# A change to a kernel

A Trainium2 kernel in Tile. Each change is traced through the code before it is run; then its result is given, and at the end why.

## The reference

~~~python
import math
import jax, jax.numpy as jnp
from jax import lax
import numpy as np
D_MODEL = 1024
BATCH = 1
SEQ = 256
DEPTH = 2
N_MIXERS = 2
N_HEADS = 16
HEAD_DIM = D_MODEL // N_HEADS
BLOCK_Q = 128
POOL_WINDOWS = (2, 4, 8, 16)
N_POOL_GROUPS = len(POOL_WINDOWS)
POOL_GROUP = D_MODEL // N_POOL_GROUPS
D_FF = 2816
PLE_DIM = 256
EPS = 1e-6
kernel_name = "hybrid_stickbreak_pool_macaron"
def rms_norm(x, g):
    xf = x.astype(jnp.float32)
    y = xf * lax.rsqrt(jnp.mean(xf * xf, axis=-1, keepdims=True) + EPS)
    return (y * g.astype(jnp.float32)).astype(x.dtype)
def swiglu(h, w_gu, w_down):
    gate, up = jnp.split(h @ w_gu, 2, axis=-1)
    return (jax.nn.silu(gate) * up) @ w_down
def stick_breaking_attention(h, w_qkv, q_gain, k_gain, w_o):
    B, S, _ = h.shape
    q, k, v = jnp.split(h @ w_qkv, 3, axis=-1)
    q = rms_norm(q.reshape(B, S, N_HEADS, HEAD_DIM), q_gain)
    k = rms_norm(k.reshape(B, S, N_HEADS, HEAD_DIM), k_gain)
    v = v.reshape(B, S, N_HEADS, HEAD_DIM)
    q, k, v = (t.transpose(0, 2, 1, 3) for t in (q, k, v))
    scale = 1.0 / math.sqrt(HEAD_DIM)
    outs = []
    for blk in range(S // BLOCK_Q):
        t0 = blk * BLOCK_Q
        t1 = t0 + BLOCK_Q
        qb = q[:, :, t0:t1]
        kb = k[:, :, :t1]
        vb = v[:, :, :t1]
        z = jnp.einsum('bhqd,bhkd->bhqk', qb, kb).astype(jnp.float32) * scale
        qpos = t0 + jnp.arange(BLOCK_Q)
        kpos = jnp.arange(t1)
        causal = kpos[None, :] < qpos[:, None]
        log_stay = jnp.where(causal, jax.nn.log_sigmoid(-z), 0.0)
        log_after = lax.cumsum(log_stay, axis=3, reverse=True) - log_stay
        weights = jnp.where(causal, jnp.exp(jax.nn.log_sigmoid(z) + log_after), 0.0)
        outs.append(jnp.einsum('bhqk,bhkd->bhqd', weights.astype(vb.dtype), vb))
    o = jnp.concatenate(outs, axis=2)
    o = o.transpose(0, 2, 1, 3).reshape(B, S, D_MODEL)
    return o @ w_o
def multiscale_pool_mixer(h, w_in, w_grp, scale):
    B, S, _ = h.shape
    u = (h @ w_in).reshape(B, S, N_POOL_GROUPS, POOL_GROUP)
    uf = u.astype(jnp.float32)
    c = jnp.cumsum(uf, axis=1)
    pos = jnp.arange(S)
    outs = []
    for gi, w in enumerate(POOL_WINDOWS):
        cg = c[:, :, gi]
        cpad = jnp.pad(cg, ((0, 0), (w, 0), (0, 0)))
        wsum = cpad[:, w:] - cpad[:, :S]
        cnt = jnp.minimum(pos + 1, w).astype(jnp.float32)
        outs.append(wsum / cnt[None, :, None] - uf[:, :, gi])
    pooled = jnp.stack(outs, axis=2).astype(h.dtype)
    y = jnp.einsum('bsgc,gcd->bsgd', pooled, w_grp).reshape(B, S, D_MODEL)
    return y * scale
def setup_inputs(seed: int = 0) -> dict:
    key = jax.random.key(seed)
    ks = iter(jax.random.split(key, 32))
    n_a = (DEPTH + 1) // 2
    n_b = DEPTH // 2
    f32 = jnp.float32
    def w(shape, fan_in):
        return jax.random.normal(next(ks), shape, f32) * fan_in ** -0.5
    def gain(shape):
        return 1.0 + 0.05 * jax.random.normal(next(ks), shape, f32)
    return {
        "x": jax.random.normal(next(ks), (BATCH, SEQ, D_MODEL), f32),
        "p": jax.random.normal(next(ks), (DEPTH, BATCH, SEQ, PLE_DIM), f32),
        "norm_ffn1": gain((DEPTH, D_MODEL)),
        "w_ffn1_gu": w((DEPTH, D_MODEL, 2 * D_FF), D_MODEL),
        "w_ffn1_down": w((DEPTH, D_FF, D_MODEL), D_FF),
        "norm_mix": gain((DEPTH, D_MODEL)),
        "w_qkv": w((n_a, D_MODEL, 3 * D_MODEL), D_MODEL),
        "q_norm": gain((n_a, HEAD_DIM)),
        "k_norm": gain((n_a, HEAD_DIM)),
        "w_o": w((n_a, D_MODEL, D_MODEL), D_MODEL),
        "w_pool_in": w((n_b, D_MODEL, D_MODEL), D_MODEL),
        "w_pool_grp": w((n_b, N_POOL_GROUPS, POOL_GROUP, POOL_GROUP), POOL_GROUP),
        "pool_scale": gain((n_b, D_MODEL)),
        "norm_ffn2": gain((DEPTH, D_MODEL)),
        "w_ffn2_gu": w((DEPTH, D_MODEL, 2 * D_FF), D_MODEL),
        "w_ffn2_down": w((DEPTH, D_FF, D_MODEL), D_FF),
        "norm_ple": gain((DEPTH, D_MODEL)),
        "w_ple_gate": w((DEPTH, D_MODEL, D_MODEL), D_MODEL),
        "w_ple_proj": w((DEPTH, PLE_DIM, D_MODEL), PLE_DIM),
    }
def reference(x, p, norm_ffn1, w_ffn1_gu, w_ffn1_down, norm_mix, w_qkv, q_norm,
              k_norm, w_o, w_pool_in, w_pool_grp, pool_scale, norm_ffn2,
              w_ffn2_gu, w_ffn2_down, norm_ple, w_ple_gate, w_ple_proj):
    for i in range(DEPTH):
        x = x + 0.5 * swiglu(rms_norm(x, norm_ffn1[i]), w_ffn1_gu[i], w_ffn1_down[i])
        h = rms_norm(x, norm_mix[i])
        j = i // N_MIXERS
        if i % N_MIXERS == 0:
            mix = stick_breaking_attention(h, w_qkv[j], q_norm[j], k_norm[j], w_o[j])
        else:
            mix = multiscale_pool_mixer(h, w_pool_in[j], w_pool_grp[j], pool_scale[j])
        x = x + mix
        x = x + 0.5 * swiglu(rms_norm(x, norm_ffn2[i]), w_ffn2_gu[i], w_ffn2_down[i])
        gate = jax.nn.sigmoid(rms_norm(x, norm_ple[i]) @ w_ple_gate[i])
        x = x + gate * (p[i] @ w_ple_proj[i])
    return x
_drawn_inputs = setup_inputs
def setup_inputs(seed=0):
    import zlib
    import numpy as np
    out = dict(_drawn_inputs(seed))
    spreads = {}
    factors = {'q_norm': 4.678,
     'k_norm': 5.097,
     'norm_ffn2': 2.755,
     'norm_ple': 24.031,
     'pool_scale': 3.589}
    for name, (base, spread) in spreads.items():
        noise = np.random.default_rng([zlib.crc32(name.encode()), seed]).standard_normal(out[name].shape)
        drawn = base * np.exp(spread * noise) if base else spread * noise
        out[name] = __import__('jax').numpy.asarray(drawn.astype(out[name].dtype))
    for name, factor in factors.items():
        out[name] = (out[name] * factor).astype(out[name].dtype)
    return out
~~~

## The kernel

This version passes the check below.

~~~python
from contextlib import ExitStack, nullcontext
import numpy as np
import concourse.bacc as bacc
import concourse.bass as bass
import concourse.tile as tile
from concourse import mybir
from concourse._compat import with_exitstack
from concourse.bass_utils import run_bass_kernel_spmd
F32 = mybir.dt.float32
F32R = mybir.dt.float32r
AF = mybir.ActivationFunctionType
ALU = mybir.AluOpType
P = 128
D = 1024
S = 256
DEPTH = 2
NC = D // P
DFF = 2816
NFF = DFF // P
NPAIR = 8
EPS = 1e-6
MASKED = -float(2.0**100)
UNIT = 16 * P
WINDOWS = (2, 4, 8, 16)
PAD = 16
G_NORM = 0
G_POOL = 64
G_QK = 72
G_COLS = 74
UNITS_FFN = NFF + NFF // 2
UNITS_PLE = 5
UNITS = (2 * UNITS_FFN + UNITS_PLE) * DEPTH + 16 + 5
@with_exitstack
def trunk(ctx: ExitStack, tc: tile.TileContext, xT, pT, gains, wts, outT):
    nc = tc.nc
    PSUM = bass.MemoryType.PSUM
    const = ctx.enter_context(tc.tile_pool(name="const", bufs=1))
    wpool = ctx.enter_context(tc.tile_pool(name="wpool", bufs=3))
    act = ctx.enter_context(tc.tile_pool(name="act", bufs=1))
    tmp = ctx.enter_context(tc.tile_pool(name="tmp", bufs=2))
    psum = ctx.enter_context(tc.tile_pool(name="psum", bufs=1, space=PSUM))
    bufs_of = {"mm": 3, "z": 3, "st": 1, "o": 1}
    uid = [0]
    def name(s):
        uid[0] += 1
        return f"{s}_{uid[0]}"
    def bank(tag):
        return psum.tile([P, 512], F32, tag=tag, bufs=bufs_of[tag], name=name(tag))
    turn = [0]
    def next_bank():
        turn[0] += 1
        return bank("mm" if turn[0] % 2 else "z")
    def mm(out, lhsT, rhs, start, stop):
        nc.tensor.matmul(out, lhsT, rhs, start=start, stop=stop, skip_group_check=True)
    def f(ap):
        return ap.bitcast(F32)
    def dup(ap):
        return ap.unsqueeze(1).to_broadcast([P, 2, S])
    raw, split = {}, {}
    def load(u):
        if u >= UNITS or u in raw:
            return
        t = wpool.tile([P, UNIT], F32, tag="raw", name=name("raw"))
        if u == 0:
            n = UNIT // 4
            for i in range(4):
                c = slice(2 * i, 2 * i + 2)
                nc.sync.dma_start(x[:, c], xT[:, c])
                c = slice(i * n, (i + 1) * n)
                nc.sync.dma_start(t[:, c], wts[u, :, c])
        else:
            nc.sync.dma_start(t, wts[u])
        raw[u] = t
    def divide(u):
        if u >= UNITS or u in split:
            return
        load(u)
        h = wpool.tile([P, UNIT], F32R, tag="wh", name=name("wh"))
        lo = wpool.tile([P, UNIT], F32R, tag="wl", name=name("wl"))
        pieces = 4 if u == 0 else 2
        n = UNIT // pieces
        for i in range(pieces):
            c = slice(i * n, (i + 1) * n)
            nc.scalar.activation(h[:, c], raw[u][:, c], AF.Copy)
            nc.vector.tensor_sub(lo[:, c], raw[u][:, c], f(h[:, c]))
        split[u] = (h, lo)
        raw[u] = None
    def unit(u):
        for v in range(u, u + 4):
            load(v)
        divide(u)
        divide(u + 1)
        return split[u]
    def tile_of(u0, i):
        h, lo = unit(u0 + i // 16)
        c = slice((i % 16) * P, (i % 16 + 1) * P)
        return h[:, c], lo[:, c]
    def mm3(out, w, x, start, stop):
        (wh, wl), (xh, xl) = w, x
        mm(out, wh, xh, start, False)
        mm(out, wh, xl, False, False)
        mm(out, wl, xh, False, stop)
    x = act.tile([P, NC, S], F32, name="x")
    g = const.tile([P, G_COLS], F32, name="g")
    nc.scalar.dma_start(g, gains)
    load(0)
    meanw = const.tile([P, P], F32R, name="meanw")
    nc.vector.memset(f(meanw), 1.0 / D)
    meanc = const.tile([P, 1], F32, name="meanc")
    nc.vector.memset(meanc, 1.0 / D)
    blkw = const.tile([P, P], F32R, name="blkw")
    nc.gpsimd.memset(f(blkw), 0.0)
    for i in range(2):
        nc.gpsimd.memset(f(blkw[64 * i : 64 * i + 64, 64 * i : 64 * i + 64]), 1.0 / 64)
    eps = const.tile([P, 1], F32, name="eps")
    nc.gpsimd.memset(eps, EPS)
    ident = const.tile([P, P], F32R, name="ident")
    tri = const.tile([P, P], F32R, name="tri")
    neg = const.tile([P, P], F32R, name="neg")
    mask = const.tile([P, 2, P], F32R, name="mask")
    def attention_constants():
        def build(dst, fills):
            t = tmp.tile([P, P], F32, tag="cb", name=name("cb"))
            nc.gpsimd.memset(t, fills[0])
            for pat, op, fill in fills[1:]:
                nc.gpsimd.affine_select(
                    out=t, in_=t, pattern=[[pat, P]], compare_op=op, fill=fill, base=0,
                    channel_multiplier=1 if pat == -1 else -1,
                )
            for d in dst:
                nc.vector.tensor_copy(d, t)
        build([ident], [1.0, (-1, ALU.is_ge, 0.0), (1, ALU.is_ge, 0.0)])
        build([tri], [-1.0, (-1, ALU.is_ge, 0.0)])
        build([neg], [-1.0])
        build([mask[:, 0], mask[:, 1]], [MASKED, (-1, ALU.is_ge, 0.0)])
    xh = xl = None
    acc = r = None
    def begin_norm():
        nonlocal xh, xl, acc
        xh = act.tile([P, NC, S], F32R, tag="xh", bufs=2, name=name("xh"))
        xl = act.tile([P, NC, S], F32R, tag="xl", bufs=2, name=name("xl"))
        acc = tmp.tile([P, S], F32, tag="acc", name=name("acc"))
    def norm_chunk(which, layer, d, first):
        col = G_NORM + (which * DEPTH + layer) * NC + d
        gc = g[:, col : col + 1]
        nc.scalar.activation(xh[:, d], x[:, d], AF.Copy, scale=gc)
        nc.vector.scalar_tensor_tensor(
            out=xl[:, d], in0=x[:, d], scalar=gc, in1=f(xh[:, d]), op0=ALU.mult, op1=ALU.subtract
        )
        if first:
            nc.gpsimd.tensor_mul(acc, x[:, d], x[:, d])
        else:
            sq = tmp.tile([P, S], F32, tag="sq", name=name("sq"))
            nc.gpsimd.tensor_mul(sq, x[:, d], x[:, d])
            nc.gpsimd.tensor_add(acc, acc, sq)
    def rsqrt_newton(y, v, bias, w, tag):
        t = tmp.tile([P, w], F32, tag=tag + "t", name=name("t"))
        nc.vector.tensor_mul(t, y, y)
        nc.vector.scalar_tensor_tensor(out=t, in0=v, scalar=bias, in1=t, op0=ALU.add, op1=ALU.mult)
        nc.vector.tensor_scalar(out=t, in0=t, scalar1=-0.5, scalar2=1.5, op0=ALU.mult, op1=ALU.add)
        nc.vector.tensor_mul(y, y, t)
    special = None
    def activate(out, in_, func, **kw):
        nonlocal special
        special = nc.scalar.activation(out, in_, func, **kw)
    def ln_exp_tables(first):
        with tc.issue_after(special.ins) if special is not None else nullcontext():
            tables = nc.scalar.preload_act_table_set("natural_log_exp_and_others")
        with tc.issue_after(tables.ins):
            first()
    def statistics(columns=False):
        nonlocal r
        st = bank("st")
        ah = tmp.tile([P, S], F32R, tag="ah", bufs=1, name=name("ah"))
        al = tmp.tile([P, S], F32R, tag="al", bufs=1, name=name("al"))
        nc.scalar.activation(ah, acc, AF.Copy)
        nc.vector.tensor_sub(al, acc, f(ah))
        mm(st[:, :S], meanw, ah, True, False)
        mm(st[:, :S], meanw, al, False, True)
        if columns:
            for t in range(2):
                mm(st[:, S + t : S + t + 1], acc[:, t * P : (t + 1) * P], meanc, True, True)
        r = tmp.tile([P, S], F32, tag="r", name=name("r"))
        ln_exp_tables(lambda: nc.scalar.activation(r, st[:, :S], AF.Ln, bias=eps))
        nc.scalar.activation(r, r, AF.Exp, scale=-0.5)
        rsqrt_newton(r, st[:, :S], EPS, S, "r")
        if not columns:
            return None
        ms = st[:, S : S + 2]
        rc = tmp.tile([P, 2], F32, tag="rc", bufs=1, name="rc")
        nc.scalar.activation(rc, ms, AF.Ln, bias=eps)
        nc.scalar.activation(rc, rc, AF.Exp, scale=-0.5)
        rsqrt_newton(rc, ms, EPS, 2, "rc")
        epsms = tmp.tile([P, S], F32, tag="epsms", bufs=1, name="epsms")
        nc.vector.tensor_scalar(
            out=epsms, in0=st[:, :S], scalar1=EPS, scalar2=EPS, op0=ALU.add, op1=ALU.mult
        )
        return rc, epsms
    def project(u, out, src, order=range(NC), halves=(0, 1), start=None, stop=None):
        start = order[0] if start is None else start
        stop = order[-1] if stop is None else stop
        two = isinstance(out, list)
        for i in halves:
            dst = out[i][:, :S] if two else out[:, i * S : (i + 1) * S]
            for k in order:
                mm3(
                    dst, tile_of(u, i * 8 + k), (src[0][:, k], src[1][:, k]),
                    (two or i == 0) and k == start, k == stop,
                )
    def project_late(u, out, src, order, late):
        a, b = order[: NC - late], order[NC - late :]
        project(u, out, src, a, start=order[0], stop=order[-1])
        project(u, out, src, b, start=order[0], stop=order[-1])
    def ffn(u0, order, late, last_norm):
        with tc.tile_pool(name=name("ffn"), bufs=1) as pool:
            hh = pool.tile([P, NFF, S], F32R, name=name("hh"))
            hl = pool.tile([P, NFF, S], F32R, name=name("hl"))
            for j in range(NFF):
                ps = next_bank()
                if j == 0:
                    project_late(u0, ps, (xh, xl), order, late)
                    statistics()
                else:
                    project(u0 + j, ps, (xh, xl))
                s = tmp.tile([P, S], F32, tag="s", name=name("s"))
                nc.vector.tensor_mul(s, ps[:, :S], r)
                activate(s, s, AF.Silu)
                nc.vector.tensor_mul(s, s, ps[:, S:])
                nc.scalar.activation(hh[:, j], s, AF.Copy)
                nc.vector.tensor_sub(hl[:, j], s, f(hh[:, j]))
            r_ffn = r
            begin_norm()
            for d in range(NC):
                ps = next_bank()
                for k in range(NFF):
                    mm3(
                        ps[:, :S], tile_of(u0 + NFF, d * NFF + k), (hh[:, k], hl[:, k]),
                        k == 0, k == NFF - 1,
                    )
                t = tmp.tile([P, S], F32, tag="s", name=name("s"))
                with tc.high_priority():
                    nc.vector.scalar_tensor_tensor(
                        out=t, in0=ps[:, :S], scalar=0.5, in1=r_ffn, op0=ALU.mult, op1=ALU.mult
                    )
                    nc.vector.tensor_add(x[:, d], x[:, d], t)
                    last_norm(d, d == 0)
        return u0 + UNITS_FFN
    def attention(u0, layer):
        uqk = [u0, u0 + 1] + [u0 + j for j in range(6, 12)]
        uv, uo = u0 + 2, u0 + 12
        with tc.tile_pool(name=name("attn"), bufs=1) as pool:
            vh = pool.tile([P, 2, D], F32R, name="vh")
            vl = pool.tile([P, 2, D], F32R, name="vl")
            oh = pool.tile([P, NC, S], F32R, name="oh")
            ol = pool.tile([P, NC, S], F32R, name="ol")
            gq = tmp.tile([P, 1], F32, tag="gq", bufs=1, name="gq")
            nc.vector.tensor_scalar_mul(gq, g[:, G_QK : G_QK + 1], 0.125)
            gk = g[:, G_QK + 1 : G_QK + 2]
            def zeroed(nm):
                t = pool.tile([P, 2, 512], F32R, name=nm)
                nc.vector.memset(f(t[:, :, :P]), 0.0)
                return t
            sph, spl, wh_, wl_ = (zeroed(n) for n in ("sph", "spl", "pwh", "pwl"))
            qk, zs = {}, {}
            def heads_qk(j):
                ps = bank("mm")
                if j == 0:
                    project_late(uqk[j], ps, (xh, xl), list(range(NC)), 1)
                else:
                    project(uqk[j], ps, (xh, xl))
                return ps
            def square_qk(ps):
                sq = pool.tile([P, 512], F32, tag="qkt", name=name("qksq"))
                h = pool.tile([P, 512], F32R, tag="sqh", name=name("sqh"))
                lo = pool.tile([P, 512], F32R, tag="sql", name=name("sql"))
                nc.scalar.activation(h, ps, AF.Square)
                nc.scalar.activation(sq, ps, AF.Square)
                nc.gpsimd.tensor_sub(lo, sq, f(h))
                return h, lo
            def norm_qk(j, ps, sq):
                ms = bank("st")
                mm(ms, blkw, sq[0], True, False)
                mm(ms, blkw, sq[1], False, True)
                v = pool.tile([P, 512], F32, tag="sqh", name=name("qkv"))
                nc.vector.tensor_add(
                    v.rearrange("p (a b) -> p a b", a=2), ms.rearrange("p (a b) -> p a b", a=2),
                    dup(epsms),
                )
                y = pool.tile([P, 512], F32, tag="sql", name=name("qky"))
                nc.scalar.activation(y, v, AF.Ln)
                nc.scalar.activation(y, y, AF.Exp, scale=-0.5)
                t = pool.tile([P, 512], F32, tag="qkt", name=name("qkt"))
                nc.gpsimd.tensor_mul(t, y, y)
                nc.vector.scalar_tensor_tensor(
                    out=t, in0=t, scalar=-0.5, in1=v, op0=ALU.mult, op1=ALU.mult
                )
                nc.vector.scalar_tensor_tensor(
                    out=y, in0=t, scalar=1.5, in1=y, op0=ALU.add, op1=ALU.mult
                )
                for i, gain in enumerate((gq, gk)):
                    c = slice(i * S, (i + 1) * S)
                    nc.vector.scalar_tensor_tensor(
                        out=y[:, c], in0=ps[:, c], scalar=gain, in1=y[:, c],
                        op0=ALU.mult, op1=ALU.mult,
                    )
                h = pool.tile([P, 512], F32R, tag="qkh", bufs=3, name=name("qkh"))
                lo = pool.tile([P, 512], F32R, tag="qkl", bufs=3, name=name("qkl"))
                nc.scalar.activation(h, y, AF.Copy)
                nc.vector.tensor_sub(lo, y, f(h))
                qk[j] = (h, lo)
            def scores(j):
                h, lo = qk.pop(j)
                sp = pool.tile([P, 2, 384], F32, tag="sp", name=name("sp"))
                zs[j] = []
                for a in range(2):
                    z = bank("z")
                    zs[j].append(z)
                    rows = slice(64 * a, 64 * a + 64)
                    for kt, c in ((1, slice(0, S)), (0, slice(S, 2 * S))):
                        ks = slice(S + kt * P, S + kt * P + P)
                        mm(z[:, c], h[rows, ks], h[rows, :S], kt == 1, False)
                        mm(z[:, c], h[rows, ks], lo[rows, :S], False, False)
                        mm(z[:, c], lo[rows, ks], h[rows, :S], False, False)
                    mm(z[:, P : 3 * P], ident, mask.rearrange("p a b -> p (a b)"), False, True)
                    e = pool.tile([P, 384], F32, tag="e", bufs=2, name=name("e"))
                    nc.scalar.activation(e, z[:, P:], AF.Abs)
                    nc.scalar.activation(e, e, AF.Exp, scale=-1.0)
                    nc.scalar.activation(e, e, AF.Ln, bias=1.0)
                    nc.vector.scalar_tensor_tensor(
                        out=sp[:, a], in0=z[:, P:], scalar=0.0, in1=e, op0=ALU.max, op1=ALU.add
                    )
                    nc.vector.tensor_copy(sph[:, a, P:], sp[:, a])
                    nc.gpsimd.tensor_sub(spl[:, a, P:], sp[:, a], f(sph[:, a, P:]))
            def stick(j):
                w = pool.tile([P, 2, 384], F32, tag="w", name=name("w"))
                for a in range(2):
                    z = zs[j][a]
                    mm(z, tri, sph[:, a], False, False)
                    mm(z, tri, spl[:, a], False, False)
                    mm(z[:, S:], neg, sph[:, a, :S], False, False)
                    mm(z[:, S:], neg, spl[:, a, :S], False, True)
                    nc.scalar.activation(w[:, a], z[:, P:], AF.Exp)
                    nc.scalar.activation(wh_[:, a, P:], w[:, a], AF.Copy)
                    nc.gpsimd.tensor_sub(wl_[:, a, P:], w[:, a], f(wh_[:, a, P:]))
                del zs[j]
            def gather(j):
                o = bank("o")
                c = slice(j * P, (j + 1) * P)
                o3 = o.rearrange("p (a b) -> p a b", a=2)
                for t in range(2):
                    q = slice(0, S) if t == 1 else slice(S, 2 * S)
                    mm(o3, vh[:, t, c], wh_[:, :, q], t == 0, False)
                    mm(o3, vh[:, t, c], wl_[:, :, q], False, False)
                    mm(o3, vl[:, t, c], wh_[:, :, q], False, t == 1)
                for a in range(2):
                    rows = slice(64 * a, 64 * a + 64)
                    src = o[rows, a * S : (a + 1) * S]
                    nc.scalar.activation(oh[rows, j], src, AF.Copy)
                    nc.vector.tensor_sub(ol[rows, j], src, f(oh[rows, j]))
            def values_product(k, vb):
                wh, wl = unit(uv + k // 2)
                for t in range(2):
                    c = slice(t * P, (t + 1) * P)
                    for half in range(2):
                        w = slice((k % 2) * D + half * 512, (k % 2) * D + half * 512 + 512)
                        mm(vb[t][half], xh[:, k, c], wh[:, w], k == 0, False)
                        mm(vb[t][half], xh[:, k, c], wl[:, w], False, False)
                        mm(vb[t][half], xl[:, k, c], wh[:, w], False, k == NC - 1)
            ps0 = heads_qk(0)
            rc, epsms = statistics(columns=True)
            sq0 = square_qk(ps0)
            ps1 = heads_qk(1)
            norm_qk(0, ps0, sq0)
            sq1 = square_qk(ps1)
            vb = [[bank("z"), bank("z")], [bank("z"), bank("o")]]
            for k in range(NC):
                values_product(k, vb)
                if k == 1:
                    norm_qk(1, ps1, sq1)
            for t in range(2):
                for half in range(2):
                    c = slice(half * 512, half * 512 + 512)
                    nc.scalar.activation(vh[:, t, c], vb[t][half], AF.Copy, scale=rc[:, t : t + 1])
                    nc.vector.scalar_tensor_tensor(
                        out=vl[:, t, c], in0=vb[t][half], scalar=rc[:, t : t + 1],
                        in1=f(vh[:, t, c]), op0=ALU.mult, op1=ALU.subtract,
                    )
            for j in range(2, NPAIR):
                ps = heads_qk(j)
                sq = square_qk(ps)
                if j >= 4:
                    gather(j - 4)
                if j >= 3:
                    stick(j - 3)
                scores(j - 2)
                norm_qk(j, ps, sq)
            src = (oh, ol)
            ob = [bank("mm") for _ in range(3)]
            def w_o(u, *order):
                project(uo + u, ob[u], src, order, start=0, stop=7)
            w_o(0, 0, 1, 2, 3)
            gather(4)
            stick(5)
            scores(6)
            w_o(1, 0, 1, 2, 3, 4)
            gather(5)
            stick(6)
            scores(7)
            w_o(0, 4, 5)
            w_o(2, 0, 1, 2)
            gather(6)
            stick(7)
            w_o(1, 5)
            w_o(2, 3, 4, 5)
            gather(7)
            w_o(0, 6)
            w_o(1, 6)
            w_o(2, 6)
            begin_norm()
            def residual(u, halves):
                for d, ps in zip((2 * u, 2 * u + 1), halves):
                    with tc.high_priority():
                        nc.vector.tensor_add(x[:, d], x[:, d], ps)
                        norm_chunk(2, layer, d, d == 0)
            for u in range(3):
                w_o(u, 7)
                residual(u, (ob[u][:, :S], ob[u][:, S:]))
            last = [bank("z"), bank("z")]
            project(uo + 3, last, src)
            residual(3, [t[:, :S] for t in last])
        return u0 + 16
    def pooling(u0, layer, embedding):
        ug = u0 + 5
        with tc.tile_pool(name=name("pool"), bufs=2) as pool:
            invcnt = pool.tile([P, 4, S], F32, tag="invcnt", bufs=1, name="invcnt")
            for gi in (3, 2, 1, 0):
                nc.gpsimd.memset(invcnt[:, gi], 1.0 / WINDOWS[gi])
                for t in range(WINDOWS[gi] - 1):
                    nc.gpsimd.memset(invcnt[:, gi, t : t + 1], 1.0 / (t + 1))
            parts = {}
            for i, gi in enumerate((3, 2, 1, 0)):
                ps = next_bank()
                if i == 0:
                    project_late(u0, ps, (xh, xl), list(range(NC)), 1)
                    statistics()
                else:
                    project(u0 + i, ps, (xh, xl))
                u = pool.tile([P, 2, PAD + S], F32, tag="u", name=name("u"))
                nc.gpsimd.memset(u[:, :, :PAD], 0.0)
                nc.vector.tensor_mul(
                    u[:, :, PAD:], ps.rearrange("p (a b) -> p a b", a=2), dup(r)
                )
                s, reach = u, 1
                for step in range(gi + 1):
                    n = pool.tile([P, 2, PAD + S], F32, tag=f"s{step % 2}", name=name("s"))
                    lo = 2 * reach - 1
                    (nc.gpsimd if gi > 1 else nc.vector).tensor_add(
                        n[:, :, lo:], s[:, :, lo:], s[:, :, lo - reach : PAD + S - reach]
                    )
                    s, reach = n, 2 * reach
                m = pool.tile([P, 2, S], F32, tag="m", name=name("m"))
                nc.vector.tensor_mul(m, s[:, :, PAD:], dup(invcnt[:, gi]))
                nc.vector.tensor_sub(m, m, u[:, :, PAD:])
                h = pool.tile([P, 2, S], F32R, tag="ph", bufs=4, name=name("ph"))
                lo_ = pool.tile([P, 2, S], F32R, tag="pl", bufs=4, name=name("pl"))
                nc.scalar.activation(h, m, AF.Copy)
                nc.vector.tensor_sub(lo_, m, f(h))
                parts[gi] = (h, lo_)
            embedding(0, 1)
            begin_norm()
            for gi in (3, 2, 1, 0):
                ps = next_bank()
                wh, wl = unit(ug)
                h, lo_ = parts[gi]
                for half in range(2):
                    for k in range(2):
                        c0 = (gi * 2 + k) * S + half * P
                        c = slice(c0, c0 + P)
                        mm3(
                            ps[:, half * S : (half + 1) * S], (wh[:, c], wl[:, c]),
                            (h[:, k], lo_[:, k]), k == 0, k == 1,
                        )
                for half in range(2):
                    d = 2 * gi + half
                    with tc.high_priority():
                        nc.vector.scalar_tensor_tensor(
                            out=x[:, d], in0=ps[:, half * S : (half + 1) * S],
                            scalar=g[:, G_POOL + d : G_POOL + d + 1], in1=x[:, d],
                            op0=ALU.mult, op1=ALU.add,
                        )
                        norm_chunk(2, layer, d, d == 6)
            embedding(2, 3)
        return u0 + 6
    def embedding_of(u0, layer, pool, p):
        eh = pool.tile([P, 2, S], F32R, name=name("eh"))
        el = pool.tile([P, 2, S], F32R, name=name("el"))
        nc.scalar.activation(eh, p, AF.Copy)
        nc.gpsimd.tensor_sub(el, p, f(eh))
        proj = pool.tile([P, NC, S], F32, name=name("proj"))
        def some(*which):
            for i in which:
                wh, wl = unit(u0)
                ps = next_bank()
                for half in range(2):
                    for k in range(2):
                        c0 = k * D + (2 * i + half) * P
                        c = slice(c0, c0 + P)
                        mm3(
                            ps[:, half * S : (half + 1) * S], (wh[:, c], wl[:, c]),
                            (eh[:, k], el[:, k]), k == 0, k == 1,
                        )
                nc.scalar.activation(
                    proj[:, 2 * i : 2 * i + 2].rearrange("p a b -> p (a b)"), ps, AF.Copy
                )
        return proj, some
    def embed(u0, proj, after):
        xs = (xh, xl)
        for i in range(4):
            banks = [next_bank(), next_bank()]
            if i == 0:
                project_late(u0, banks, xs, list(range(NC)), 1)
                statistics()
                if after is not None:
                    begin_norm()
            else:
                project(u0 + i, banks, xs)
            for half in range(2):
                d = 2 * i + half
                t = tmp.tile([P, S], F32, tag="s", name=name("gate"))
                with tc.high_priority():
                    nc.vector.tensor_mul(t, banks[half][:, :S], r)
                    activate(t, t, AF.Sigmoid)
                    nc.vector.tensor_mul(t, t, proj[:, d])
                    nc.vector.tensor_add(x[:, d], x[:, d], t)
                    if after is not None:
                        after(d, d == 0)
                if after is None:
                    nc.sync.dma_start(outT[:, d], x[:, d])
        return u0 + 4
    with tc.manual_schedule(engines={mybir.EngineType.PE, mybir.EngineType.SP}):
        begin_norm()
        for d in range(NC):
            norm_chunk(0, 0, d, d == 0)
        up = list(range(NC))
        u = 0
        for layer in range(DEPTH):
            late = 1
            u = ffn(u, up, late, lambda d, first: norm_chunk(1, layer, d, first))
            p = act.tile([P, 2, S], F32, tag="p", name=name("p"))
            nc.sync.dma_start(p, pT[:, layer])
            if layer == 0:
                attention_constants()
                u = attention(u, layer)
            with tc.tile_pool(name=name("embed"), bufs=1) as pool:
                if layer == 0:
                    proj, embedding = embedding_of(u, layer, pool, p)
                    embedding(0, 1, 2, 3)
                    u, order, late = u + 1, up, 1
                else:
                    proj, embedding = embedding_of(u + 4, layer, pool, p)
                    u = pooling(u, layer, embedding)
                    order, late = [6, 7, 4, 5, 2, 3, 0, 1], 2
                u = ffn(u, order, late, lambda d, first: norm_chunk(3, layer, d, first))
                if layer + 1 < DEPTH:
                    u = embed(u, proj, lambda d, first: norm_chunk(0, layer + 1, d, first))
                else:
                    u = embed(u, proj, None)
        assert u == UNITS
def _tiles(w):
    k, m = w.shape
    return w.reshape(k // P, P, m // P, P).transpose(2, 1, 0, 3)
def _pairs(w, order=None):
    t = _tiles(w)
    if order is not None:
        t = t[order]
    n = t.shape[0] // 2
    return t.reshape(n, 2, P, -1).transpose(0, 2, 1, 3).reshape(n, P, UNIT)
def _stream(tiles):
    flat = tiles.transpose(1, 0, 2).reshape(P, -1, UNIT)
    return flat.transpose(1, 0, 2)
def _embed_unit(w):
    return w.reshape(2, P, D).transpose(1, 0, 2).reshape(1, P, UNIT)
def _ffn_units(gu, down):
    order = [t + half * NFF for t in range(NFF) for half in range(2)]
    return [_pairs(gu, order), _stream(_tiles(down).reshape(NC, P, -1))]
def _weights(a):
    parts = []
    for i in range(DEPTH):
        parts += _ffn_units(a["w_ffn1_gu"][i], a["w_ffn1_down"][i])
        if i % 2 == 0:
            w = a["w_qkv"][i // 2]
            order = [t + half * NC for t in range(NC) for half in range(2)]
            qk = _pairs(w[:, : 2 * D], order)
            parts.append(qk[:2])
            parts.append(w[:, 2 * D :].reshape(4, 2, P, D).transpose(0, 2, 1, 3).reshape(4, P, UNIT))
            parts.append(qk[2:])
            parts.append(_pairs(a["w_o"][i // 2]))
            parts.append(_embed_unit(a["w_ple_proj"][i]))
        else:
            parts.append(_pairs(a["w_pool_in"][i // 2], [6, 7, 4, 5, 2, 3, 0, 1]))
            parts.append(_embed_unit(a["w_ple_proj"][i]))
            w = a["w_pool_grp"][i // 2]
            parts.append(w.reshape(4, 2, P, S).transpose(2, 0, 1, 3).reshape(1, P, UNIT))
        parts += _ffn_units(a["w_ffn2_gu"][i], a["w_ffn2_down"][i])
        parts.append(_pairs(a["w_ple_gate"][i]))
    return np.ascontiguousarray(np.concatenate(parts, axis=0))
def _gains(a):
    cols = []
    for n in ("norm_ffn1", "norm_mix", "norm_ffn2", "norm_ple"):
        which = ("norm_ffn1", "norm_mix", "norm_ffn2", "norm_ple").index(n)
        assert which * DEPTH * NC == len(cols)
        order = a[n].reshape(DEPTH * NC, P)
        cols += [order[i] for i in range(DEPTH * NC)]
    cols += list(a["pool_scale"][0].reshape(NC, P))
    for n in ("q_norm", "k_norm"):
        cols.append(np.concatenate([a[n][0], a[n][0]]))
    return np.ascontiguousarray(np.stack(cols, axis=1))
def kernel(**inputs):
    a = {k: np.asarray(v) for k, v in inputs.items()}
    feeds = {
        "xT": np.ascontiguousarray(a["x"][0].T.reshape(NC, P, S).transpose(1, 0, 2)),
        "pT": np.ascontiguousarray(
            a["p"][:, 0].transpose(0, 2, 1).reshape(DEPTH, 2, P, S).transpose(2, 0, 1, 3)
        ),
        "gains": _gains(a),
        "wts": _weights(a),
    }
    nc = bacc.Bacc("TRN2", target_bir_lowering=False, num_devices=1)
    aps = {
        k: nc.dram_tensor(k, v.shape, F32, kind="ExternalInput").ap() for k, v in feeds.items()
    }
    out = nc.dram_tensor("outT", (P, NC, S), F32, kind="ExternalOutput").ap()
    with tile.TileContext(nc) as tc:
        trunk(tc, aps["xT"], aps["pT"], aps["gains"], aps["wts"], out)
    res = run_bass_kernel_spmd(nc, [feeds], core_ids=[0])
    o = res.results[0]["outT"]
    return np.ascontiguousarray(o.transpose(1, 0, 2).reshape(D, S).T[None])
~~~

## The check

Each version is built for the chip and then run in the instruction-level simulator with its race detector on. The run must end, and the outputs must be finite and agree with the reference within bounds. A version can fail by a data race, a semaphore race, a deadlock, NaN or inf, wrong values, a read of memory that it has not written, or a refusal by the build. The simulator fills memory that was never written with NaN and refuses most reads of bytes that still belong to an earlier tile. Tile gives a tile its slot at its first write; tiles of one tag take their slots in the order in which the code first writes them, while other ready work may be reordered; a deadlock over slots is found when the kernel is built.

## Change 1, to the kernel above

~~~diff
--- before.py
+++ after.py
@@ -39,7 +39,7 @@
     act = ctx.enter_context(tc.tile_pool(name="act", bufs=1))
     tmp = ctx.enter_context(tc.tile_pool(name="tmp", bufs=2))
     psum = ctx.enter_context(tc.tile_pool(name="psum", bufs=1, space=PSUM))
-    bufs_of = {"mm": 3, "z": 3, "st": 1, "o": 1}
+    bufs_of = {"mm": 2, "z": 4, "st": 1, "o": 1}
     uid = [0]
     def name(s):
         uid[0] += 1
@@ -49,7 +49,7 @@
     turn = [0]
     def next_bank():
         turn[0] += 1
-        return bank("mm" if turn[0] % 2 else "z")
+        return bank("z" if turn[0] % 3 else "mm")
     def mm(out, lhsT, rhs, start, stop):
         nc.tensor.matmul(out, lhsT, rhs, start=start, stop=stop, skip_group_check=True)
     def f(ap):
@@ -85,12 +85,16 @@
             nc.vector.tensor_sub(lo[:, c], raw[u][:, c], f(h[:, c]))
         split[u] = (h, lo)
         raw[u] = None
+    newest = [0]
     def unit(u):
+        newest[0] = u
         for v in range(u, u + 4):
             load(v)
         divide(u)
         divide(u + 1)
         return split[u]
+    def ahead():
+        divide(newest[0] + 2)
     def tile_of(u0, i):
         h, lo = unit(u0 + i // 16)
         c = slice((i % 16) * P, (i % 16 + 1) * P)
@@ -120,7 +124,7 @@
     mask = const.tile([P, 2, P], F32R, name="mask")
     def attention_constants():
         def build(dst, fills):
-            t = tmp.tile([P, P], F32, tag="cb", name=name("cb"))
+            t = tmp.tile([P, P], F32, tag="cb", bufs=1, name=name("cb"))
             nc.gpsimd.memset(t, fills[0])
             for pat, op, fill in fills[1:]:
                 nc.gpsimd.affine_select(
@@ -150,7 +154,7 @@
         if first:
             nc.gpsimd.tensor_mul(acc, x[:, d], x[:, d])
         else:
-            sq = tmp.tile([P, S], F32, tag="sq", name=name("sq"))
+            sq = tmp.tile([P, S], F32, tag="sq", bufs=1, name=name("sq"))
             nc.gpsimd.tensor_mul(sq, x[:, d], x[:, d])
             nc.gpsimd.tensor_add(acc, acc, sq)
     def rsqrt_newton(y, v, bias, w, tag):
@@ -215,19 +219,25 @@
         with tc.tile_pool(name=name("ffn"), bufs=1) as pool:
             hh = pool.tile([P, NFF, S], F32R, name=name("hh"))
             hl = pool.tile([P, NFF, S], F32R, name=name("hl"))
-            for j in range(NFF):
-                ps = next_bank()
-                if j == 0:
-                    project_late(u0, ps, (xh, xl), order, late)
-                    statistics()
-                else:
-                    project(u0 + j, ps, (xh, xl))
+            def gated(j, ps):
                 s = tmp.tile([P, S], F32, tag="s", name=name("s"))
                 nc.vector.tensor_mul(s, ps[:, :S], r)
                 activate(s, s, AF.Silu)
                 nc.vector.tensor_mul(s, s, ps[:, S:])
                 nc.scalar.activation(hh[:, j], s, AF.Copy)
                 nc.vector.tensor_sub(hl[:, j], s, f(hh[:, j]))
+            for j in range(NFF):
+                ps = next_bank()
+                if j == 0:
+                    project_late(u0, ps, (xh, xl), order, late)
+                    first = ps
+                    continue
+                project(u0 + j, ps, (xh, xl))
+                if j == 1:
+                    statistics()
+                    gated(0, first)
+                gated(j, ps)
+                ahead()
             r_ffn = r
             begin_norm()
             for d in range(NC):
@@ -273,9 +283,10 @@
                 sq = pool.tile([P, 512], F32, tag="qkt", name=name("qksq"))
                 h = pool.tile([P, 512], F32R, tag="sqh", name=name("sqh"))
                 lo = pool.tile([P, 512], F32R, tag="sql", name=name("sql"))
-                nc.scalar.activation(h, ps, AF.Square)
-                nc.scalar.activation(sq, ps, AF.Square)
-                nc.gpsimd.tensor_sub(lo, sq, f(h))
+                with tc.high_priority():
+                    nc.scalar.activation(h, ps, AF.Square)
+                    nc.scalar.activation(sq, ps, AF.Square)
+                    nc.gpsimd.tensor_sub(lo, sq, f(h))
                 return h, lo
             def norm_qk(j, ps, sq):
                 ms = bank("st")
@@ -339,7 +350,8 @@
                     mm(z, tri, spl[:, a], False, False)
                     mm(z[:, S:], neg, sph[:, a, :S], False, False)
                     mm(z[:, S:], neg, spl[:, a, :S], False, True)
-                    nc.scalar.activation(w[:, a], z[:, P:], AF.Exp)
+                    with tc.high_priority():
+                        nc.scalar.activation(w[:, a], z[:, P:], AF.Exp)
                     nc.scalar.activation(wh_[:, a, P:], w[:, a], AF.Copy)
                     nc.gpsimd.tensor_sub(wl_[:, a, P:], w[:, a], f(wh_[:, a, P:]))
                 del zs[j]
@@ -385,6 +397,7 @@
                         out=vl[:, t, c], in0=vb[t][half], scalar=rc[:, t : t + 1],
                         in1=f(vh[:, t, c]), op0=ALU.mult, op1=ALU.subtract,
                     )
+            ahead()
             for j in range(2, NPAIR):
                 ps = heads_qk(j)
                 sq = square_qk(ps)
@@ -394,28 +407,31 @@
                     stick(j - 3)
                 scores(j - 2)
                 norm_qk(j, ps, sq)
+                ahead()
             src = (oh, ol)
-            ob = [bank("mm") for _ in range(3)]
+            ob = {}
             def w_o(u, *order):
+                if u not in ob:
+                    ob[u] = bank("mm" if u < 2 else "z")
                 project(uo + u, ob[u], src, order, start=0, stop=7)
-            w_o(0, 0, 1, 2, 3)
+            w_o(0, 0, 1)
             gather(4)
+            scores(6)
             stick(5)
-            scores(6)
-            w_o(1, 0, 1, 2, 3, 4)
+            w_o(0, 2, 3)
+            w_o(1, 0, 1)
             gather(5)
+            scores(7)
             stick(6)
-            scores(7)
             w_o(0, 4, 5)
-            w_o(2, 0, 1, 2)
+            w_o(1, 2, 3)
             gather(6)
             stick(7)
-            w_o(1, 5)
-            w_o(2, 3, 4, 5)
+            w_o(1, 4, 5)
+            w_o(2, 0, 1)
             gather(7)
             w_o(0, 6)
             w_o(1, 6)
-            w_o(2, 6)
             begin_norm()
             def residual(u, halves):
                 for d, ps in zip((2 * u, 2 * u + 1), halves):
@@ -423,7 +439,7 @@
                         nc.vector.tensor_add(x[:, d], x[:, d], ps)
                         norm_chunk(2, layer, d, d == 0)
             for u in range(3):
-                w_o(u, 7)
+                w_o(u, *([7], [7], range(2, 8))[u])
                 residual(u, (ob[u][:, :S], ob[u][:, S:]))
             last = [bank("z"), bank("z")]
             project(uo + 3, last, src)
@@ -445,20 +461,20 @@
                     statistics()
                 else:
                     project(u0 + i, ps, (xh, xl))
-                u = pool.tile([P, 2, PAD + S], F32, tag="u", name=name("u"))
+                u = pool.tile([P, 2, PAD + S], F32, tag="u", bufs=4, name=name("u"))
                 nc.gpsimd.memset(u[:, :, :PAD], 0.0)
                 nc.vector.tensor_mul(
                     u[:, :, PAD:], ps.rearrange("p (a b) -> p a b", a=2), dup(r)
                 )
                 s, reach = u, 1
                 for step in range(gi + 1):
-                    n = pool.tile([P, 2, PAD + S], F32, tag=f"s{step % 2}", name=name("s"))
+                    n = pool.tile([P, 2, PAD + S], F32, tag=f"s{step % 2}", bufs=4, name=name("s"))
                     lo = 2 * reach - 1
-                    (nc.gpsimd if gi > 1 else nc.vector).tensor_add(
+                    (nc.gpsimd if gi > 2 else nc.vector).tensor_add(
                         n[:, :, lo:], s[:, :, lo:], s[:, :, lo - reach : PAD + S - reach]
                     )
                     s, reach = n, 2 * reach
-                m = pool.tile([P, 2, S], F32, tag="m", name=name("m"))
+                m = pool.tile([P, 2, S], F32, tag="m", bufs=4, name=name("m"))
                 nc.vector.tensor_mul(m, s[:, :, PAD:], dup(invcnt[:, gi]))
                 nc.vector.tensor_sub(m, m, u[:, :, PAD:])
                 h = pool.tile([P, 2, S], F32R, tag="ph", bufs=4, name=name("ph"))
@@ -466,7 +482,7 @@
                 nc.scalar.activation(h, m, AF.Copy)
                 nc.vector.tensor_sub(lo_, m, f(h))
                 parts[gi] = (h, lo_)
-            embedding(0, 1)
+            embedding(0, 1, 2)
             begin_norm()
             for gi in (3, 2, 1, 0):
                 ps = next_bank()
@@ -489,13 +505,18 @@
                             op0=ALU.mult, op1=ALU.add,
                         )
                         norm_chunk(2, layer, d, d == 6)
-            embedding(2, 3)
+            embedding(3)
         return u0 + 6
-    def embedding_of(u0, layer, pool, p):
-        eh = pool.tile([P, 2, S], F32R, name=name("eh"))
-        el = pool.tile([P, 2, S], F32R, name=name("el"))
+    eh = el = None
+    def load_embedding(layer):
+        nonlocal eh, el
+        p = wpool.tile([P, 2, S], F32, tag="raw", name=name("p"))
+        nc.sync.dma_start(p, pT[:, layer])
+        eh = act.tile([P, 2, S], F32R, tag="eh", name=name("eh"))
+        el = act.tile([P, 2, S], F32R, tag="el", name=name("el"))
         nc.scalar.activation(eh, p, AF.Copy)
         nc.gpsimd.tensor_sub(el, p, f(eh))
+    def embedding_of(u0, pool):
         proj = pool.tile([P, NC, S], F32, name=name("proj"))
         def some(*which):
             for i in which:
@@ -541,23 +562,22 @@
         begin_norm()
         for d in range(NC):
             norm_chunk(0, 0, d, d == 0)
+        attention_constants()
         up = list(range(NC))
         u = 0
         for layer in range(DEPTH):
-            late = 1
+            late = 2 if layer else 1
+            load_embedding(layer)
             u = ffn(u, up, late, lambda d, first: norm_chunk(1, layer, d, first))
-            p = act.tile([P, 2, S], F32, tag="p", name=name("p"))
-            nc.sync.dma_start(p, pT[:, layer])
             if layer == 0:
-                attention_constants()
                 u = attention(u, layer)
             with tc.tile_pool(name=name("embed"), bufs=1) as pool:
                 if layer == 0:
-                    proj, embedding = embedding_of(u, layer, pool, p)
+                    proj, embedding = embedding_of(u, pool)
                     embedding(0, 1, 2, 3)
                     u, order, late = u + 1, up, 1
                 else:
-                    proj, embedding = embedding_of(u + 4, layer, pool, p)
+                    proj, embedding = embedding_of(u + 4, pool)
                     u = pooling(u, layer, embedding)
                     order, late = [6, 7, 4, 5, 2, 3, 0, 1], 2
                 u = ffn(u, order, late, lambda d, first: norm_chunk(3, layer, d, first))
~~~

### Trace

1. The diff, hunk by hunk.
   - `bufs_of`: mm 3→2, z 3→4. `next_bank` now alternates z, z, mm.
   - `newest` and `ahead()`: divides unit newest+2 early, using tags raw, wh and wl.
   - `cb` and `sq` go to bufs=1.
   - `ffn`: `gated` is split out, and statistics moves after the projection of j=1.
   - `square_qk` and the Exp in `stick` are given high priority.
   - The attention loop gets `ahead()`. In the tail, `ob` becomes lazy, with ob[2] in z, and `scores`, `stick` and `w_o` are reordered.
   - `pooling`: u, s0, s1 and m get bufs=4, gi=2 sums move to DVE, and embedding blocks are regrouped.
   - `load_embedding`: p goes into tag raw, eh and el go into `act`. `attention_constants` moves to the start.

2. PSUM: 2+4+1+1 = 8 banks, as before. `vb` takes three z and one o. Heads 0 and 1 hold both mm banks. `heads_qk(2)` needs ps0 back, and `norm_qk(0, ps0, sq0)` is written earlier. Heads 6 and 7 are released by `norm_qk(6)` and `norm_qk(7)`, before ob[0] and ob[1] are first written. No slot cycle.

3. Does `ahead()` take a wh slot still in use? In `ffn` at j=5, newest = u0+5. The divided units are u0+5 and u0+6, and the new u0+7 takes u0+4's slot, whose last matmul is already written. After the values, newest = u0+5 and u0+7 is divided, then head 2 uses u0+6. At loop j=7, newest = u0+11 and u0+13 replaces u0+10. In the tail `w_o(2, 0, 1)` asks for uo+3 while uo is still read by `w_o(0, 6)` and `w_o(0, 7)`. The copy waits, and nothing on PE before those reads needs uo+3. Closed.

4. p in tag raw. At layer 0 the SP order is unit 0, p, 1, 2, 3. Unit 2 can take unit 0's slot, which `divide(0)` frees. Unit 3 can take p's slot, freed by the eh and el instructions. At layer 1, p follows F, F+1, F+2, where F is the FFN's first unit. It takes F's slot, since F was already divided. Load F+3 takes F+1's or p's slot, freed by a divide or by the eh and el instructions, whose DMAs are already ahead on SP. No cycle. `eh` and `el` are written before `some` reads them, and layer 1's copies wait for layer 0's readers.

5. `ffn` split: `first` holds one bank while j=1 fills another. `statistics()` sets r before `gated(0, first)`, and `acc` is unchanged until the later `begin_norm()`. `hh[:, 0]` to `hh[:, 21]` are all written. Closed.

6. SBUF at the attention peak, in bytes per partition with 32-byte padding.
   - const: 320+512+32+512+32+1536+1024 = 3968.
   - wpool: 9×8192 = 73728.
   - act: 8192+32768+4096 = 45056.
   - tmp: cb 512, acc 2048, sq 1024, ah and al 2048, r 2048, rt 2048, rc 32, rct 64, epsms 1024, gq 32, s 2048 = 12928.
   - attn: vh and vl 16384, oh and ol 16384, four zeroed tiles 16384, qkt, sqh and sql 6144, qkh and qkl 12288, sp 3072, e 3072, w 3072 = 76800.
   - The sum is 212480. The Trainium skill's SBUF page gives about 208 KiB usable, which is 212992. It fits by a few hundred bytes. Pooling adds 54784 plus proj 8192 to 135680, which is well inside.

7. `cb` and `sq` with one slot: each next first write follows the copy or `tensor_add(acc, acc, sq)` of the previous tile, which depends on nothing later. Pooling's gi=2 add on DVE has SBUF operands starting in partition 0, and the shift is in the free dimension. Closed.

8. z banks in the tail. The loop ends at j=7 with `stick(4)`, `scores(5)`. Then comes `gather(4)`, `scores(6)`, `stick(5)`. zs[5] and zs[6] occupy all four z banks, and zs[4] is already consumed. `scores(7)` takes zs[5]'s banks after `stick(5)`. ob[2] is allocated after `stick(7)`. The banks allow the swap.

9. Do the other buffers between `scores` and `stick` allow it? `sph, spl, wh_, wl_ = (zeroed(n) for n in ("sph", "spl", "pwh", "pwl"))` makes one tile each for the whole attention, with no copy per pair. `scores(j)` writes `nc.vector.tensor_copy(sph[:, a, P:], sp[:, a])` and the matching spl. `stick(j)` reads `mm(z, tri, sph[:, a], False, False)` and the neg products.
   - Loop j=3: `stick(0)` reads pair 0, then `scores(1)` overwrites. Right.
   - Loop j=7: `stick(4)` reads pair 4, then `scores(5)` writes pair 5.
   - Tail: `scores(6)` writes pair 6 over pair 5, then `stick(5)` reads pair 6. Then `scores(7)` writes pair 7, and `stick(6)` reads pair 7. `stick(7)` alone is right.
   
   Tile's tracking orders each read after the latest write in the code, so this is deterministic and not a race. Pairs 5 and 6 get another pair's softplus.

10. Size of the error. The correct exponent is z minus a sum that includes its own softplus, hence at most 0. Now it is z5 minus sums of softplus(z6). The q and k gains are near 4.68 and 5.10, with rows of norm 8 before gain, so z is about 191·cos, with a spread near 24. For the key just before the query only one softplus is subtracted, and about half the time it is near 0. Over four heads and 255 queries that gives about a thousand trials. An exponent above 50 has a chance near 1% each, so several are expected, with the largest around 70. Direct overflow of Exp near 88 is possible but uncommon.

11. Downstream. `nc.scalar.activation(w[:, a], z[:, P:], AF.Exp)` then gives values beyond 1e21. `gather`, `w_o` and `residual` carry these into x. `norm_chunk(2, ...)` computes `nc.gpsimd.tensor_mul(sq, x[:, d], x[:, d])` in fp32, and any |x| above 1.8e19 squares to inf. `acc` becomes inf, `nc.vector.tensor_sub(al, acc, f(ah))` is inf − inf = NaN, and meanw spreads it over r for that token. The NaN persists through `x` to outT.

12. The rest of the tail: `w_o(0, 0, 1)` starts its bank at k=0 of the first half, and the second half overwrites cleared bits. Each ob[u] sees k=0..7 once. No further fault.

13. Ranking: build space is tight but fits, and slots and banks close. The certain fault is `scores(6)` before `stick(5)` on the single sph and spl. It is wrong on every schedule, and with these gains the lost bound on the exponent makes x large enough that its square overflows. Forecast: inf and NaN, with plainly finite wrong values the next likeliest outcome.

Verdict before the run: it produces NaN or inf (chance of passing: 3 in 100).

### Result

The version produced NaN or inf.

~~~text
NonfiniteError: acc_397_3687 has 3777 nonfinite elements, 11.5264892578125%
~~~

## Trying a fix

Step 9 found this fault. In `acc_397_3687`, 3777 nonfinite elements are 11.5264892578125% of the 128 × 256 sums, likely the overflow that steps 10 and 11 foresaw. Each `stick` must precede the next pair's `scores`; doubling `sph` and `spl` would exceed step 6's few hundred spare bytes.

~~~diff
--- before.py
+++ after.py
@@ -417,11 +417,11 @@
             w_o(0, 0, 1)
             gather(4)
+            stick(5)
             scores(6)
-            stick(5)
             w_o(0, 2, 3)
             w_o(1, 0, 1)
             gather(5)
+            stick(6)
             scores(7)
-            stick(6)
             w_o(0, 4, 5)
             w_o(1, 2, 3)
~~~

`stick(5)` and `stick(6)` now read their own pair's `sph` and `spl` before the next `scores` overwrites them, as the loop does. No tile or bank is added: `scores(7)` follows `stick(5)`, whose z banks it can take, and `ob[2]` still follows `stick(7)`. Each `gather` still reads `wh_` before the next `stick` writes it. The remaining risk is a second wrong value or slot wait hidden by the nonfinite values; none shows in the code, so a pass is likely. Chance of passing: 92 in 100.

The patched version passed the check.

The run confirms that restoring the two orders removes the failure; the patched version was not run on a chip. The patch cures the fault and gives up only the lead of `scores(6)` over `stick(5)` and of `scores(7)` over `stick(6)` in the tail. No other call pair shows the slip. No run tested each of the other hunks alone.

## Why change 1 failed

The rule comes from the code: a read takes the latest write before it in program order, so one `sph` and one `spl` can serve all pairs only while each `stick` is written before the next `scores`. The first passing kernel kept that order in its tail. A chip would be harmed too: the swapped order is properly synchronised and computes the wrong function (not run).

The trace in hindsight. Step 9 decided it; steps 10 and 11 carried the lost bound to the overflowing square, as the forecast of inf and NaN required. Recounted: 212480 bytes at the attention peak, a few hundred under the page's about 208 KiB; 54784 for pooling; four heads by 255 queries is 1020. Step 10's rates and largest exponent were estimates; 3777 elements over 128 partitions means that at least 30 token columns were hit, more than the roughly ten large exponents that step 10's 1% of a thousand trials gives; those trials counted only the key just before each query. Step 1 left out `late = 2 if layer else 1`, which no step tested; the patched version keeps it and passes. Both the failing and the patched version got past the build, so the doubts over space and slot cycles in steps 2 to 8 are settled for the simulator.

To carry over. When calls that produce and consume per-iteration data are reordered, list every tile passed between them and check that each has a copy per iteration in flight; here the PSUM banks allowed the swap, but the single `sph` and `spl` did not.
